# A change to a kernel

A Trainium2 kernel in Tile. Each change is traced through the code before it is run; then its result is given, and at the end why.

## The inputs

From the reference program:

~~~python
D_MODEL = 1024
BATCH = 1
SEQ = 512
DEPTH = 2
PLE_DIM = 256
Q_BLOCK = 128
RNN_WIDTH = 512
RNN_BLOCKS = 8
CONV_WIDTH = 4
LRU_C = 8.0
DSA_HEADS = 8
DSA_HEAD_DIM = 64
IDX_HEADS = 4
IDX_DIM = 64
DSA_TOPK_MAX = 256
MLA_HEADS = 16
MLA_Q_LORA = 512
MLA_KV_LORA = 256
MLA_NOPE = 64
MLA_ROPE = 32
MLA_V = 64
ROPE_BASE = 10000.0
D_FF = 4 * D_MODEL
DN_ALPHA = (2 * DEPTH) ** 0.25
DN_BETA = (8 * DEPTH) ** -0.25
LN_EPS = 1e-5
RMS_EPS = 1e-6
N_EVEN = (DEPTH + 1) // 2
N_ODD = DEPTH // 2
EVEN_SPLITS = (RNN_WIDTH, RNN_WIDTH, DSA_HEADS * DSA_HEAD_DIM, DSA_HEAD_DIM, DSA_HEAD_DIM,
               IDX_HEADS * IDX_DIM, IDX_DIM, IDX_HEADS)
EVEN_IN = sum(EVEN_SPLITS)
EVEN_MIX = RNN_WIDTH + DSA_HEADS * DSA_HEAD_DIM
MLA_DOWN = MLA_Q_LORA + MLA_KV_LORA + MLA_ROPE
MLA_MIX = MLA_HEADS * MLA_V
CTX_LEN = 256
GRID_W = 64
BLOCK = 128
WINDOW = 128
EPS = 1e-6
N_MOD = 6
D_FF_2 = 4 * D_MODEL
A_HEADS = 4
A_HEAD_DIM = D_MODEL // 8
A_WIDTH = A_HEADS * A_HEAD_DIM
B_HEADS = 8
def setup_inputs(seed=0):
    out = dict(first_inputs(seed))
    for name, value in second_inputs(seed + 1).items():
        if name != "x":
            out[name + "_2"] = value
    return out
def setup_inputs(seed=0):
    import zlib
    import numpy as np
    out = dict(_drawn_inputs(seed))
    spreads = {}
    factors = {'hy_conv_b': 6.707,
     'hy_ga_b': 8.0,
     'hy_gx_b': 8.0,
     'mla_q_norm': 8.0,
     'mla_kv_norm': 8.0,
     'norm1_g_2': 3.348,
     'mlstm_norm_g_2': 8.0,
     'swa_q_norm_g_2': 8.0,
     'swa_k_norm_g_2': 8.0,
     'swa_sink_2': 8.0,
     'c_q_norm_g_2': 8.0,
     'c_k_norm_g_2': 8.0}
    for name, (base, spread) in spreads.items():
        noise = np.random.default_rng([zlib.crc32(name.encode()), seed]).standard_normal(out[name].shape)
        drawn = base * np.exp(spread * noise) if base else spread * noise
        out[name] = __import__('jax').numpy.asarray(drawn.astype(out[name].dtype))
    for name, factor in factors.items():
        out[name] = (out[name] * factor).astype(out[name].dtype)
    return out
~~~

## The kernel

This version passes the check below. Parts that the changes do not touch are left out, as marked.

~~~python
# ... lines 1 to 5 stand in the diff
from concourse._compat import with_exitstack
F32 = mybir.dt.float32
F32R = mybir.dt.float32r
BF = mybir.dt.bfloat16
AF = mybir.ActivationFunctionType
ALU = mybir.AluOpType
PSUM = bass.MemoryType.PSUM
P = 128
D = 1024
S = 512
NT = 4
DFF = 4096
# ... lines 18 to 21 left out
class Net:
    def __init__(self, ctx, tc, a):
        self.tc, self.nc, self.a = tc, tc.nc, a
        pool = lambda **k: ctx.enter_context(tc.tile_pool(**k))
        self.cp = pool(name="const", bufs=1)
        self.rawp = pool(name="raw", bufs=2)
        self.wtp = pool(name="wt", bufs=11)
# ... lines 29 to 41 stand in the diff
        return self.rawp.tile(shape, F32, tag="raw", name=self.nm("raw"))
    def wt(self, shape):
        return self.wtp.tile(shape, F32R, tag="wt", name=self.nm("wt"))
    def xrow(self):
        return self.xp.tile([P, D], F32, tag="x", name=self.nm("x"))
    def act(self, shape, dt=F32R):
        return self.actp.tile(list(shape), dt, tag="act", name=self.nm("act"))
    def sm(self, shape, dt=F32, tag="s", bufs=8):
        return self.smp.tile(list(shape), dt, tag=tag, name=self.nm("sm"), bufs=bufs)
    def ps(self, tag, shape=(P, 512)):
        pool, bufs = self.pst[tag]
        return pool.tile(list(shape), F32, tag=tag, name=self.nm(tag), bufs=bufs)
# ... lines 54 to 63 stand in the diff
            if next(self.bg[0], None) is None:
                self.bg.pop(0)
    def drain(self):
# ... lines 67 to 74 stand in the diff
    def split(self, hi, lo, src, scale=None):
        nc = self.nc
        if scale is None:
            nc.scalar.copy(hi, src)
            nc.vector.tensor_tensor(lo, src, hi.bitcast(F32), op=ALU.subtract)
        else:
            nc.scalar.activation(hi, src, AF.Copy, scale=scale)
            nc.vector.scalar_tensor_tensor(lo, src, scale, hi.bitcast(F32), op0=ALU.mult, op1=ALU.subtract)
    def weight(self, pieces, cuts=()):
# ... lines 84 to 97 left out
        held = []
        for k0, k1, c0, c1 in parts:
            hi, lo = self.wt([P, k1 - k0, c1 - c0]), self.wt([P, k1 - k0, c1 - c0])
# ... lines 101 to 107 left out
        at.shape = (k, n)
        return at
    def mm3(self, ps, terms):
        seq = [(a, b) for a, _, b, _ in terms] + [(a, b) for a, _, _, b in terms] + [(a, b) for _, a, b, _ in terms]
        for i, (l, r) in enumerate(seq):
            self.nc.tensor.matmul(ps, lhsT=l, rhs=r, start=(i == 0), stop=(i == len(seq) - 1))
    def kview(self, w):
        return w.rearrange("(k p) n -> p k n", p=P)
    def bcast(self, t, vec):
# ... lines 117 to 123 stand in the diff
        nc = self.nc
        for g in range(nk // 4):
            ps = self.ps("tp", [P, 4, P])
            for j in range(4):
                f = c0 + (g * 4 + j) * P
                nc.tensor.transpose(ps[:, j, :], row[:, f:f + P], self.ident)
            self.split(xT[0][g][:, :, t * P:(t + 1) * P], xT[1][g][:, :, t * P:(t + 1) * P], ps)
# ... lines 131 to 134 left out
    def layer_norm(self, row, g, b):
        nc = self.nc
        st = self.sm([P, 2, 6], tag="st", bufs=4)
# ... lines 138 to 141 left out
        rs = self.sm([P, 1])
# ... lines 143 to 145 left out
    def lin_fm(self, pieces, xT, T, evac, tiles=None):
        nk, n = pieces[0].shape[1], sum(p.shape[2] for p in pieces)
        tiles = tiles or [(c, P) for c in range(0, n, P)]
        w = self.weight(pieces, [c for c, _ in tiles[1:] if c % (1024 // nk) == 0])
        for i, (c, m) in enumerate(tiles):
            ps = self.ps("mm", [P, T])
            self.mm3(ps[:m], [(*w(k, c, c + m), *self.xk(xT, k)) for k in range(nk)])
            evac(i, ps)
    def lin_tmp(self, groups, xT, nt, evac):
        ws = [self.weight(p) for p in groups]
        n = ws[0].shape[1]
        for t in range(nt):
            ps = self.ps("mm", [P, n])
            sl = slice(t * P, (t + 1) * P)
            terms = []
            for k in range(4 * len(ws)):
                xh, xl = self.xk(xT, k)
                terms.append((xh[:, sl], xl[:, sl], *ws[k // 4](k % 4, 0, n)))
            self.mm3(ps, terms)
            evac(t, ps)
    def lin_tm(self, w, xT, nt, evac, nk=8, cols=((0, 512), (512, 1024))):
# ... lines 167 to 215 stand in the diff
        nc.sync.dma_start(self.ident, a["c_ident"])
        self.mhalf = self.const([P, 1], name="mhalf")
        nc.vector.memset(self.mhalf, -0.5)
        self.tri = self.const([P, P], name="tri")
        nc.gpsimd.dma_start(self.tri, a["c_tri"])
        self.identb, self.trib = self.const([P, P], BF, name="identb"), self.const([P, P], BF, name="trib")
        nc.vector.tensor_copy(self.identb, self.ident)
        nc.vector.tensor_copy(self.trib, self.tri)
    def first_block(self):
        nc, a = self.nc, self.a
        rows = []
        self.bg.append(self.ada_all())
        for t in range(NT):
            r = self.xrow()
# ... lines 230 to 246 stand in the diff
        g1, b1 = (self.bcast(tmp(n[-1], [P, D]), a[n][i]) for n in ("ln1_g", "ln1_b"))
        pTs = [self.ple_in(i, t, tmp) for t in range(NT)]
        hT = self.new_xT()
        def ev(h, t, ps):
            z = rows[t][:, h * 512:(h + 1) * 512]
            nc.vector.scalar_tensor_tensor(z, z, ALPHA, ps, op0=ALU.mult, op1=ALU.add)
            if h == 1:
                self.layer_norm(rows[t], g1, b1)
                self.to_T(rows[t], hT, t)
        self.lin_tm(w_out, mixT, NT, ev)
        wp, wpv = [None, None], self.kview(a["ple_w_proj"][i])
        def evg(h, t, ps):
            if wp[h] is None:
                wp[h] = self.weight([wpv[:, :, h * 512:(h + 1) * 512]])
            sl = slice(h * 512, (h + 1) * 512)
            th = tmp("th", bufs=2)
            nc.scalar.activation(th, ps, AF.Tanh, scale=0.5)
            pp = self.ps("mm")
            self.mm3(pp, [(pTs[t][0][:, k, :], pTs[t][1][:, k, :], *wp[h](k, 0, 512)) for k in range(2)])
            nc.vector.scalar_tensor_tensor(th, th, 1.0, pp, op0=ALU.add, op1=ALU.mult)
# ... lines 267 to 279 stand in the diff
        nc.sync.dma_start(pr, a["p"][i, 0, t * P:(t + 1) * P, :])
        ps = self.ps("tp", [P, 2, P])
        for j in range(2):
            nc.tensor.transpose(ps[:, j, :], pr[:, j * P:(j + 1) * P], self.ident)
        pT = [tmp("pT", [P, 2, P], 8, F32R) for _ in range(2)]
        self.split(pT[0], pT[1], ps, scale=0.5)
        return pT
    def hybrid(self, xT):
        nc, a = self.nc, self.a
        wv = self.kview(a["hy_w_in"][0])
        w = lambda c0, c1: wv[:, :, c0:c1]
        mixT = [[None, None], [None, None]]
        with self.scope("hy") as base:
# ... lines 293 to 295 left out
            with self.scope("idx") as tmp:
# ... lines 297 to 299 left out
                def ev(i, ps):
                    nc.scalar.copy(ikk[0:64, :], ps[0:64])
                    nc.vector.tensor_copy(ikk[64:128, :], ps[0:64])
                    nc.scalar.copy(iwT, ps[64:68])
                self.lin_fm([w(1920, 1988)], xT, S, ev, tiles=[(0, 68)])
                pw = self.ps("tp", [P, NT, 4])
# ... lines 306 to 312 left out
                def ev(i, ps):
                    nc.scalar.copy(kk[0:64, :], ps[0:64])
                    nc.vector.tensor_copy(kk[64:128, :], ps[0:64])
                    nc.scalar.copy(vT, ps[64:128])
                self.lin_fm([w(1536, 1664)], xT, S, ev)
                pv = self.ps("tp", [P, NT, 64])
# ... lines 319 to 353 left out
        for _ in range(16):
# ... lines 355 to 363 left out
        sm, rs = self.sm([P, 1]), self.sm([P, 1])
# ... lines 365 to 370 left out
        pt = [tmp(f"pt{e}", [P, NT, 4, P]) for e in range(2)]
# ... lines 372 to 383 left out
            pp = self.ps("tp", [P, NT, P])
# ... lines 385 to 388 left out
        po = self.ps("po", [P, 4, P])
# ... lines 390 to 393 left out
        sl = slice(t * P, (t + 1) * P)
# ... lines 395 to 401 left out
        pp = self.ps("tp", [P, 32])
# ... lines 403 to 420 left out
            def ev(i, ps):
                f = 2 * c + i
                xr, y = un[:, f, :], xc[:, f, :]
                nc.scalar.copy(xr, ps)
                nc.vector.tensor_scalar(y, xr, pm[:, 12 + f:13 + f], pm[:, 16 + f:17 + f], op0=ALU.mult, op1=ALU.add)
                for j in range(3):
                    d = 3 - j
                    nc.vector.scalar_tensor_tensor(y[:, d:], xr[:, :S - d], pm[:, 4 * j + f:4 * j + f + 1], y[:, d:],
                                                   op0=ALU.mult, op1=ALU.add)
            self.lin_fm([w(c * 256, c * 256 + 256)], xT, S, ev)
        for f in range(4):
            pa, px = self.ps("mm"), self.ps("mm")
# ... lines 433 to 450 left out
            def ev(i, ps):
                f = 2 * c + i
                y, u = tmp("r"), tmp("q")
                nc.scalar.copy(y, ps)
                nc.scalar.activation(u, ps, AF.Square)
                nc.vector.tensor_scalar(u, u, 0.044715, 1.0, op0=ALU.mult, op1=ALU.add)
                nc.vector.tensor_tensor(u, u, y, op=ALU.mult)
                nc.scalar.activation(u, u, AF.Tanh, scale=GELU_C)
                nc.vector.scalar_tensor_tensor(u, u, 1.0, y, op0=ALU.add, op1=ALU.mult)
                nc.vector.scalar_tensor_tensor(av[:, f, :], u, 0.5, xc[:, f, :], op0=ALU.mult, op1=ALU.mult)
            self.lin_fm([w(512 + c * 256, 768 + c * 256)], xT, S, ev)
        mixT[0][0], mixT[1][0] = self.act([P, 4, S]), self.act([P, 4, S])
# ... lines 463 to 531 left out
            pt = self.ps("tp", [P, 3, P])
# ... lines 533 to 546 left out
            ps = self.ps("mm")
# ... lines 548 to 550 left out
        def ev(i, ps):
            if i < 2:
                for e in range(2):
                    nc.scalar.activation(q[i][0:64, e, :], ps[e * 64:e * 64 + 64], AF.Copy, scale=sc)
                return
            qr, q2 = base("qr"), base("q2")
            nc.scalar.activation(qr, ps, AF.Copy, scale=sc)
            p2 = self.ps("mm")
            nc.tensor.matmul(p2, lhsT=sw, rhs=qr, start=True, stop=True)
            nc.vector.tensor_tensor(q2, p2, rc[:, 1, :], op=ALU.mult)
            nc.vector.tensor_tensor(qr, qr, rc[:, 0, :], op=ALU.mult)
            for j in range(4):
                nc.vector.tensor_tensor(q[j // 2][64:96, j % 2, :], qr[32 * j:32 * j + 32], q2[32 * j:32 * j + 32],
                                        op=ALU.add)
        self.lin_fm([uq[:, :, g * 384:(g + 1) * 384]], cqT, S, ev)
        for t in range(NT):
            ps = self.ps("mm", [P, 256])
# ... lines 568 to 571 left out
    def mla_pair(self, j, q, kk, v, mixT, tmp):
        nc = self.nc
        po = self.ps("po")
        self.tick(3)
        for t in range(NT):
            W = (t + 1) * P
            pts = []
            for e in range(2):
# ... lines 580 to 582 left out
                mn, nl = self.sm([P, 1]), tmp("nl", bufs=3)
                nc.vector.tensor_reduce(mn, ps[:, :W], axis=mybir.AxisListType.X, op=ALU.min)
                self.softmax_neg(nl[:, :W], ps[:, :W], mn)
                pp = self.ps("tp", [P, NT, P])
                for kb in range(t + 1):
                    nc.tensor.transpose(pp[:, kb, :], nl[:, kb * P:(kb + 1) * P], self.ident)
                pt = tmp("pt", [P, NT, P], 3)
                nc.scalar.copy(pt[:, :t + 1, :], pp[:, :t + 1, :])
                pts.append(pt)
            for kb in range(t + 1):
                for e in range(2):
                    nc.tensor.matmul(po[e * 64:e * 64 + 64, t * P:W], lhsT=v[kb][:, e * 64:e * 64 + 64],
                                     rhs=pts[e][:, kb, :], start=(kb == 0), stop=(kb == t))
        self.split(mixT[0][j // 4][:, j % 4, :], mixT[1][j // 4][:, j % 4, :], po)
    def ada_start(self, tmp):
        nc, a = self.nc, self.a
# ... lines 599 to 605 stand in the diff
        nc.scalar.copy(cx, pc)
        nc.scalar.activation(th, cx, AF.Tanh, scale=0.5)
        nc.vector.tensor_scalar(th, th, 1.0, 0.5, op0=ALU.add, op1=ALU.mult)
        for v in range(2):
# ... lines 610 to 618 stand in the diff
                yield from self.ada(l, sc, md[l], tmp)
    def ada(self, l, sc, md_dram, tmp):
        nc, a = self.nc, self.a
        wv = self.kview(a["ada_w_2"][l])
        def rows(tag, v, c):
            t = tmp(tag, [P, P])
            nc.gpsimd.dma_start(t, bass.AP(tensor=v.tensor, offset=v.offset + c * 512, ap=[[P, 4], [0, 32], [1, P]]))
            return t
        gain = {2: ("norm1_g_2", 0), 3: ("norm1_g_2", 1), 8: ("norm2_g_2", 0), 9: ("norm2_g_2", 1)}
        for c in range(12):
            bi = rows("bi", a["ada_b_2"][l], c)
            ps = self.ps("ad", [P, P])
            for k0 in range(0, 8, 2):
# ... lines 632 to 637 left out
                if k0 == 2:
                    yield True
            md = tmp("md", [P, P], 2)
            nc.vector.tensor_tensor(md, ps, bi, op=ALU.add)
            if c in gain:
                n, x = gain[c]
                nc.vector.scalar_tensor_tensor(md, md, 1.0, rows("gn", a[n][l], x), op0=ALU.add, op1=ALU.mult)
# ... lines 645 to 653 stand in the diff
        sh, g = self.mod_row(tmp("sh", [P, D]), mod, v, i), self.mod_row(tmp("g", [P, D]), mod, v, i + 1)
        for t, r in enumerate(rows):
            h = tmp("h", [P, D], 2)
            ms, rs = self.sm([P, 1]), self.sm([P, 1])
            nc.scalar.activation(h, r, AF.Square, accum_out=ms)
            self.rsqrt(rs, ms, 1.0 / D, 1e-6)
            nc.vector.scalar_tensor_tensor(h, r, rs[:, 0:1], g, op0=ALU.mult, op1=ALU.mult)
            nc.vector.tensor_tensor(h, h, sh, op=ALU.add)
            self.to_T(h, xT, t)
    def gated_out(self, rows, w, mixT, mod, v, tmp):
        nc = self.nc
        gt = self.mod_row(tmp("gate", [P, D]), mod, v, 2)
        def ev(h, t, ps):
            sl = slice(h * 512, (h + 1) * 512)
            y = tmp("y", bufs=2)
# ... lines 669 to 730 stand in the diff
                with self.scope("qkv") as tmp:
                    ngk, ngq, gbias = tmp("ngk", [P, 64]), tmp("ngq", [P, 64]), tmp("gb", [P, 16])
                    self.bcast(ngk, a["swa_k_norm_g_2"][0])
                    self.bcast(ngq, a["swa_q_norm_g_2"][0])
                    nc.vector.tensor_scalar(ngq, ngq, -0.125, None, op0=ALU.mult)
                    self.bcast(gbias, a["ab_gate_b_2"][0])
                    rope = None
                    if not ctx:
                        rope = tmp("rope", [P, NT, 2, 64])
                        nc.gpsimd.dma_start(rope, a["c_rope64"])
                    def ev_gk(t, ps):
                        nc.vector.tensor_tensor(gt[:, t, :], ps[:, 0:16], gbias, op=ALU.add)
                        y = tmp("ky", [P, P], 2)
                        self.head_norm(y.rearrange("p (h d) -> p h d", d=64), ps[:, 16:144], 2, 64, ngk,
                                       rope and rope[:, t], tmp)
                        pt = self.ps("tp", [P, P])
                        nc.tensor.transpose(pt, y, self.ident)
# ... lines 748 to 764 stand in the diff
                def ev_og(t, ps):
# ... lines 766 to 775 stand in the diff
                        nc.scalar.activation(kaT[:, f, :], ps, AF.Copy, scale=128 ** -0.5)
                        pt = self.ps("tp", [P, n, P])
                        for t in range(n):
# ... lines 779 to 796 stand in the diff
        self.rsqrt(rs, ms, 1.0 / d, eps)
        y = tmp("ny", bufs=2)[:, :n]
        nc.vector.tensor_tensor(v(y), v(ps), rs[:, :, None].to_broadcast([P, nh, d]), op=ALU.mult)
        gb = g[:, None, :].to_broadcast([P, nh, d])
        split = lambda x: x if len(out.shape) == 3 else x.rearrange("p (k j) d -> p k j d", k=2)
        if rope is None:
# ... lines 803 to 812 left out
        nc.vector.tensor_tensor(out, split(v(y)), split(v(z)), op=ALU.add)
    def gates(self, gt, n, st, ml):
        nc, a = self.nc, self.a
        T = n * P
        keep = {"g": ml("g_f", [P, n, 5, 36]), "b": ml("g_b", [P, n, 5, 4]), "cw": ml("cw", [P, 8, n])}
# ... lines 818 to 834 left out
                ps = self.ps("mm", [36, T])
# ... lines 836 to 871 left out
            pc = self.ps("tp", [P, 8, n])
# ... lines 873 to 875 left out
                pt = self.ps("tp", [P, 5, 36])
# ... lines 877 to 879 left out
            pb = self.ps("tp", [P, n, 5, 4])
# ... lines 881 to 888 left out
    def mlstm(self, qaT, kaT, ktok, va, og, tk, n, st, ctx, mixT, tmp):
        nc, a = self.nc, self.a
        T = n * P
# ... lines 892 to 895 left out
        for h in range(4):
# ... lines 897 to 903 left out
            for d in range(2):
                mb = self.ps("mb", [P, T])
# ... lines 906 to 909 left out
                E = tmp("E", [P, T], 2)
# ... lines 911 to 954 left out
            ms, rs = self.sm([P, n], tag="ms"), self.sm([P, n], tag="ms")
            sq = tmp("E", [P, T], 2).rearrange("p (c t) -> p c t", t=P)
            nc.scalar.activation(sq, x, AF.Square)
            nc.vector.tensor_reduce(ms, sq, axis=mybir.AxisListType.X, op=ALU.add)
            self.rsqrt(rs, ms, 1.0 / P, 1e-6)
# ... lines 960 to 965 stand in the diff
            self.split(mixT[0][0][:, h, :], mixT[1][0][:, h, :], pt.rearrange("p c t -> p (c t)"))
    def swa(self, qbT, st, n, ctx, mixT, tmp):
        nc, a = self.nc, self.a
        K, V = st["k"], st["v"]
# ... lines 970 to 977 stand in the diff
            elif t == 0:
                pieces, m0 = [(256, 512), (0, 256)], 384
            else:
                pieces, m0 = [(0, 256), (256 + (t - 1) * P, min(768, 256 + (t + 2) * P))], 0
            keys = [k for p in pieces for k in range(p[0], p[1], P)]
            W = len(keys) * P
            po = self.ps("mm", [P, 4, P])
            for kv in range(2):
                o = slice(kv * 64, kv * 64 + 64)
                ps_ = []
                for j in range(4):
                    h = kv * 4 + j
                    ps = self.ps("s2", [P, 1024])
                    x = 0
                    for k0, k1 in pieces:
                        while k0 < k1:
                            w = min(k1 - k0, 512 - x % 512)
# ... lines 995 to 1001 stand in the diff
                    nc.scalar.activation(p[:, :W], p[:, :W], AF.Exp, bias=mn, scale=-1.0, accum_out=sm)
                    nc.scalar.activation(es, ns[:, h:h + 1], AF.Exp, bias=mn, scale=-1.0)
                    nc.vector.tensor_tensor(sm, sm, es, op=ALU.add)
# ... lines 1005 to 1015 stand in the diff
            self.split(mixT[0][1][:, :, sl], mixT[1][1][:, :, sl], po)
    def c_keys(self, rows, hT, tmp, kT, vv, rope):
        nc, a = self.nc, self.a
        wv = self.kview(a["c_w_in_2"][0])
        gk = tmp("gk", [P, P])
        self.bcast(gk, a["c_k_norm_g_2"][0])
        def ev(t, ps):
            y = tmp("ky", [P, 256], 2)
            self.head_norm(y.rearrange("p (h d) -> p h d", d=P), ps[:, 0:256], 2, P, gk, rope and rope[:, t], tmp)
            pt = self.ps("tp", [P, 2, P])
            for j in range(2):
                nc.tensor.transpose(pt[:, j, :], y[:, j * P:(j + 1) * P], self.ident)
            sl = slice(t * P, (t + 1) * P)
# ... lines 1029 to 1075 stand in the diff
        nc = self.nc
        sl = slice(t * P, (t + 1) * P)
        ps_ = []
        for j in range(4):
            ps = self.ps("s2", [P, 1024])
            qh, ql = qT[0][k][:, j, sl], qT[1][k][:, j, sl]
            for x, kT in ((0, kl[0]), (512, kc[0])):
                self.mm3(ps[:, x:x + kT[0].shape[2]], [(qh, ql, kT[0][:, k, :], kT[1][:, k, :])])
            p, mn = tmp("p", [P, 768], 5), self.sm([P, 1])
# ... lines 1085 to 1087 left out
        po = self.ps("mm")
        for i in range(6):
            pp = self.ps("tp", [P, 4, P])
# ... lines 1091 to 1134 left out
    kv = np.asarray(inp["mla_w_ukv"])[0].reshape(256, 4, 4, 2, 64)
# ... lines 1136 to 1160 left out
~~~

## The check

Each version is built for the chip and then run in the instruction-level simulator with its race detector on. The run must end, and the outputs must be finite and agree with the reference within bounds. A version can fail by a data race, a semaphore race, a deadlock, NaN or inf, wrong values, a read of memory that it has not written, or a refusal by the build. The simulator fills memory that was never written with NaN and refuses most reads of bytes that still belong to an earlier tile. Tile gives a tile its slot at its first write; tiles of one tag take their slots in the order in which the code first writes them, while other ready work may be reordered; a deadlock over slots is found when the kernel is built.

## Change 1, to the kernel above

~~~diff
--- before.py
+++ after.py
@@ -1,5 +1,6 @@
+import copy
 import math
-from contextlib import ExitStack, contextmanager
+from contextlib import ExitStack, contextmanager, nullcontext
 import concourse.bass as bass
 import concourse.tile as tile
 from concourse import mybir
@@ -29,13 +30,13 @@
         self.xp = pool(name="x", bufs=4)
         self.actp = pool(name="act", bufs=8)
         self.smp = pool(name="sm", bufs=4)
-        self.n = 0
+        self.n, self.prefix, self.side = 0, "", "left"
         self.pst = {}
         self.bg = []
         self.dram = ctx.enter_context(tc.tile_pool(name="dram", bufs=1, space=bass.MemoryType.DRAM))
     def nm(self, s):
         self.n += 1
-        return f"{s}_{self.n}"
+        return f"{self.prefix}{s}_{self.n}"
     def const(self, shape, dt=F32, name="c"):
         return self.cp.tile(shape, dt, name=self.nm(name))
     def raw(self, shape):
@@ -54,10 +55,14 @@
     @contextmanager
     def psum(self, **bufs):
         old = dict(self.pst)
-        with self.tc.tile_pool(name=self.nm("ps"), bufs=1, space=PSUM) as p:
+        with self.tc.tile_pool(name=self.nm("ps"), bufs=1, space=PSUM, side=self.side) as p:
             self.pst.update({k: (p, b) for k, b in bufs.items()})
             yield
         self.pst = old
+    def background(self):
+        b = copy.copy(self)
+        b.prefix, b.side, b.pst = "b", "right", {}
+        return b
     def tick(self, n=1):
         while n > 0 and self.bg:
             n -= 1
@@ -67,8 +72,8 @@
         while self.bg:
             self.tick()
     @contextmanager
-    def scope(self, name, side="left"):
-        with self.tc.tile_pool(name=self.nm(name), bufs=1, side=side) as p:
+    def scope(self, name):
+        with self.tc.tile_pool(name=self.nm(name), bufs=1, side=self.side) as p:
             def tile_(tag, shape=(P, 512), bufs=1, dt=F32):
                 return p.tile(list(shape), dt, tag=tag, name=self.nm(tag), bufs=bufs)
             yield tile_
@@ -117,7 +122,10 @@
         self.nc.sync.dma_start(t, bass.AP(tensor=vec.tensor, offset=vec.offset, ap=[[0, P], [1, vec.shape[0]]]))
         return t
     def new_xT(self, T=S, nk=8):
-        return [[self.act([P, 4, T]) for _ in range(nk // 4)] for _ in range(2)]
+        if 2 * T > S:
+            return [[self.act([P, 4, T]) for _ in range(nk // 4)] for _ in range(2)]
+        both = [self.act([P, 2, 4, T]) for _ in range(nk // 4)]
+        return [[b[:, i] for b in both] for i in range(2)]
     def xk(self, xT, k):
         return xT[0][k // 4][:, k % 4, :], xT[1][k // 4][:, k % 4, :]
     def to_T(self, row, xT, t, nk=8, c0=0):
@@ -167,49 +175,66 @@
         wv = self.kview(w)
         for h, (c0, c1) in enumerate(cols):
             self.lin_tmp([[wv[:, g:g + 4, c0:c1]] for g in range(0, nk, 4)], xT, nt, lambda t, ps: evac(h, t, ps))
-    def mlp(self, w1, w2, xT, T, acc, tmp):
+    def mlp(self, w1, w2, streams, acc, tmp, ch=256, pace=0):
         nc = self.nc
         w1v, w2v = self.kview(w1), self.kview(w2)
-        nh = DFF // 512
+        nk = ch // P
         def up(c):
-            hid = [self.act([P, 4, T]) for _ in range(2)]
-            def ev(base):
-                def f(i, ps):
-                    r = tmp("r", [P, T], 2)
-                    nc.scalar.activation(r, ps, AF.Relu)
-                    nc.scalar.activation(hid[0][:, base + i, :], r, AF.Square)
-                    q = tmp("q", [P, T], 2)
-                    nc.vector.tensor_tensor(q, r, r, op=ALU.mult)
-                    nc.vector.tensor_tensor(hid[1][:, base + i, :], q, hid[0][:, base + i, :].bitcast(F32), op=ALU.subtract)
-                return f
-            for s in range(2):
-                c0 = c * 512 + s * 256
-                self.lin_fm([w1v[:, :, c0:c0 + 256]], xT, T, ev(2 * s))
+            hid = []
+            for _, T in streams:
+                if T != S:
+                    x = tmp("hid", [P, 2, nk, T], 2, F32R)
+                    hid.append((x[:, 0], x[:, 1]))
+                elif nk == 2:
+                    x = self.act([P, 2, nk, T])
+                    hid.append((x[:, 0], x[:, 1]))
+                else:
+                    hid.append((self.act([P, nk, T]), self.act([P, nk, T])))
+            def ev(x, i, ps, T):
+                r, q = tmp("r", [P, T], 2), tmp("q", [P, T])
+                nc.scalar.activation(r, ps, AF.Relu)
+                hi, lo = hid[x][0][:, i, :], hid[x][1][:, i, :]
+                nc.scalar.activation(hi, r, AF.Square)
+                nc.vector.tensor_tensor(q, r, r, op=ALU.mult)
+                nc.vector.tensor_tensor(lo, q, hi.bitcast(F32), op=ALU.subtract)
+            for c0 in range(0, ch, 256):
+                w = self.weight([w1v[:, :, c * ch + c0:c * ch + c0 + 256]], [P])
+                for i in range(2):
+                    for x, (xT, T) in enumerate(streams):
+                        ps = self.ps("mm", [P, T])
+                        self.mm3(ps, [(*w(k, i * P, i * P + P), *self.xk(xT, k)) for k in range(8)])
+                        ev(x, c0 // P + i, ps, T)
+            self.tick(pace)
             return hid
         def down(c, hid):
+            wv = w2v[:, c * nk:(c + 1) * nk, :]
+            if nk == 2:
+                w = self.weight([wv], [512])
             for h in range(2):
-                w = self.weight([w2v[:, c * 4:c * 4 + 4, h * 512:(h + 1) * 512]])
-                for t in range(T // P):
-                    ps = self.ps("mm")
-                    self.mm3(ps, [(hid[0][:, k, t * P:(t + 1) * P], hid[1][:, k, t * P:(t + 1) * P],
-                                   *w(k, 0, 512)) for k in range(4)])
-                    acc(h, t, ps, c)
+                h0 = h * 512
+                if nk != 2:
+                    w, h0 = self.weight([wv[:, :, h * 512:(h + 1) * 512]]), 0
+                for x, (_, T) in enumerate(streams):
+                    for t in range(T // P):
+                        ps = self.ps("mm")
+                        sl = slice(t * P, (t + 1) * P)
+                        self.mm3(ps, [(hid[x][0][:, k, sl], hid[x][1][:, k, sl], *w(k, h0, h0 + 512)) for k in range(nk)])
+                        acc(x, h, t, ps, c)
+            self.tick(pace)
         prev = None
-        for c in range(nh):
+        for c in range(DFF // ch):
             hid = up(c)
             if prev is not None:
                 down(c - 1, prev)
             prev = hid
-        down(nh - 1, prev)
+        down(DFF // ch - 1, prev)
     def run(self, out):
         self.setup()
-        with self.psum(mm=2, s=2, tp=2, po=1, ad=1):
+        with self.psum(mm=2):
             rows = self.first_block()
-            self.drain()
-        with self.psum(mm=2, tp=2):
             self.second_block(rows)
-        for t, r in enumerate(rows):
-            self.nc.sync.dma_start(out[0, t * P:(t + 1) * P, :], r)
+            for t, r in enumerate(rows):
+                self.nc.sync.dma_start(out[0, t * P:(t + 1) * P, :], r)
     def setup(self):
         nc, a = self.nc, self.a
         self.ident = self.const([P, P], name="ident")
@@ -230,17 +255,19 @@
             nc.sync.dma_start(r, a["x"][0, t * P:(t + 1) * P, :])
             rows.append(r)
         for i in range(2):
-            xT = self.new_xT()
-            for t in range(NT):
-                self.to_T(rows[t], xT, t)
-            if i == 0:
-                mixT = self.hybrid(xT)
-                w_out = a["hy_w_out"][0]
-            else:
-                mixT = self.mla(xT)
-                w_out = a["mla_w_out"][0]
-            with self.scope("post") as tmp:
-                self.post(i, rows, mixT, w_out, tmp)
+            with self.psum(s=2, tp=2, po=1):
+                xT = self.new_xT()
+                for t in range(NT):
+                    self.to_T(rows[t], xT, t)
+                mixT = self.mla(xT) if i else self.hybrid(xT)
+            with self.scope("post") as tmp, self.psum(tp=2, mm=3):
+                hT = self.post(i, rows, mixT, a["mla_w_out" if i else "hy_w_out"][0], tmp)
+            if i:
+                self.drain()
+                self.bg.append(self.context_mixer())
+            with self.scope("mlp") as tmp:
+                self.post_mlp(i, rows, hT, tmp)
+        self.drain()
         return rows
     def post(self, i, rows, mixT, w_out, tmp):
         nc, a = self.nc, self.a
@@ -267,13 +294,17 @@
             z = rows[t][:, sl]
             nc.vector.scalar_tensor_tensor(z, z, ALPHA, th, op0=ALU.mult, op1=ALU.add)
         self.lin_tm(a["ple_w_gate"][i], hT, NT, evg)
+        return hT
+    def post_mlp(self, i, rows, hT, tmp):
+        nc, a = self.nc, self.a
         g2, b2 = (self.bcast(tmp(n[-1], [P, D]), a[n][i]) for n in ("ln2_g", "ln2_b"))
-        def acc(h, t, ps, c):
+        ch = 256 if i else 512
+        def acc(x, h, t, ps, c):
             z = rows[t][:, h * 512:(h + 1) * 512]
             nc.vector.tensor_tensor(z, z, ps, op=ALU.add)
-            if c == DFF // 512 - 1 and h == 1:
+            if c == DFF // ch - 1 and h == 1:
                 self.layer_norm(rows[t], g2, b2)
-        self.mlp(a["mlp_w1"][i], a["mlp_w2"][i], hT, S, acc, tmp)
+        self.mlp(a["mlp_w1"][i], a["mlp_w2"][i], [(hT, S)], acc, tmp, ch, 1)
     def ple_in(self, i, t, tmp):
         nc, a = self.nc, self.a
         pr = tmp("pr", [P, 256])
@@ -599,7 +630,7 @@
         cr = tmp("cr", [16, P])
         nc.gpsimd.dma_start(cr[0:8], a["c_2"][0].rearrange("(k p) -> k p", p=P))
         nc.gpsimd.dma_start(cr[8:16], a["c_ctx_2"].rearrange("(k p) -> k p", p=P))
-        pc = self.ps("tp", [P, 16])
+        pc = self.ps("ad", [P, 16])
         nc.tensor.transpose(pc, cr, self.ident[0:16, 0:16])
         cx, th, sc = tmp("cx", [P, 16]), tmp("th", [P, 16]), tmp("sc", [P, 8, 32])
         nc.gpsimd.memset(sc, 0.0)
@@ -610,9 +641,11 @@
             nc.vector.tensor_tensor(sc[:, :, v], th[:, 8 * v:8 * v + 8], cx[:, 8 * v:8 * v + 8], op=ALU.mult)
         return sc
     def ada_all(self):
+        return self.background().ada_both(self)
+    def ada_both(self, top):
         md = [self.dram.tile([2, 12, 4, P], F32, name=self.nm("mod")) for _ in range(2)]
-        self.mods = [m.rearrange("v c j n -> v (c j n)") for m in md]
-        with self.scope("ada", "right") as tmp:
+        top.mods = [m.rearrange("v c j n -> v (c j n)") for m in md]
+        with self.scope("ada") as tmp, self.psum(ad=1):
             sc = self.ada_start(tmp)
             yield True
             for l in range(2):
@@ -645,9 +678,9 @@
             for j in range(4):
                 nc.gpsimd.dma_start(md_dram[:, c, j, :], md[32 * j:32 * j + 2])
             yield True
-    def mod_row(self, t, mod, v, i):
-        src = mod[v, i * D:(i + 1) * D]
-        self.nc.gpsimd.dma_start(t, bass.AP(tensor=src.tensor, offset=src.offset, ap=[[0, P], [1, D]]))
+    def mod_row(self, t, mod, v, i, c0=0, n=D):
+        src = mod[v, i * D + c0:i * D + c0 + n]
+        self.nc.gpsimd.dma_start(t, bass.AP(tensor=src.tensor, offset=src.offset, ap=[[0, P], [1, n]]))
         return t
     def modulate(self, rows, mod, v, i, xT, tmp):
         nc = self.nc
@@ -669,62 +702,77 @@
             nc.vector.tensor_tensor(y, ps, gt[:, sl], op=ALU.mult)
             nc.vector.tensor_tensor(rows[t][:, sl], rows[t][:, sl], y, op=ALU.add)
         self.lin_tm(w, mixT, len(rows), ev)
-    def gated_mlp(self, l, rows, mod, v):
-        nc, a = self.nc, self.a
-        n = len(rows)
-        hT = self.new_xT(T=n * P)
-        with self.scope("mod") as tmp:
-            self.modulate(rows, mod, v, 3, hT, tmp)
-        with self.scope("mlp") as tmp:
-            gt = self.mod_row(tmp("gate", [P, D]), mod, v, 5)
-            ys = [tmp("ys", [P, D], n) for _ in range(n)]
-            def acc(h, t, ps, c):
+    def gated_mlp(self, l, rows, crow=None):
+        nc, a = self.nc, self.a
+        mod = self.mods[l]
+        streams, held = [], [rows] + ([crow] if crow else [])
+        with self.scope("mod") as tmp, self.psum(tp=2):
+            for v, rs in enumerate(held):
+                hT = self.new_xT(T=len(rs) * P)
+                self.modulate(rs, mod, v, 3, hT, tmp)
+                streams.append((hT, len(rs) * P))
+        ch = 256 if crow else 512
+        with self.scope("mlp") as tmp, self.psum(mm=4):
+            ys = [[tmp(f"ys{v}", [P, D], len(rs)) for _ in rs] for v, rs in enumerate(held)]
+            gt = {}
+            def acc(v, h, t, ps, c):
                 sl = slice(h * 512, (h + 1) * 512)
-                y = ys[t][:, sl]
+                y = ys[v][t][:, sl]
                 if c == 0:
                     nc.scalar.copy(y, ps)
                 else:
                     nc.vector.tensor_tensor(y, y, ps, op=ALU.add)
-                if c == DFF // 512 - 1:
-                    nc.vector.tensor_tensor(y, y, gt[:, sl], op=ALU.mult)
-                    nc.vector.tensor_tensor(rows[t][:, sl], rows[t][:, sl], y, op=ALU.add)
-            self.mlp(a["mlp_w1_2"][l], a["mlp_w2_2"][l], hT, n * P, acc, tmp)
+                if c == DFF // ch - 1:
+                    if (v, h) not in gt:
+                        gt[v, h] = self.mod_row(tmp("gate", bufs=2), mod, v, 5, h * 512, 512)
+                    nc.vector.tensor_tensor(y, y, gt[v, h], op=ALU.mult)
+                    nc.vector.tensor_tensor(held[v][t][:, sl], held[v][t][:, sl], y, op=ALU.add)
+            self.mlp(a["mlp_w1_2"][l], a["mlp_w2_2"][l], streams, acc, tmp, ch)
+    def context_mixer(self):
+        self.keep_pool = self.tc.tile_pool(name="keep", bufs=1, side="right")
+        self.keep = self.keep_pool.__enter__()
+        self.cx_dram = self.dram.tile([2, P, D], F32, name="cx")
+        return self.background().context_mix(self)
+    def context_mix(self, top):
+        nc, a = self.nc, self.a
+        keep = lambda n, shape: self.keep.tile(shape, F32, tag=n, name=n)
+        st = top.st = {"C": keep("C", [P, 8, 129]), "m": keep("m0", [36, 1]), "k": keep("kbT", [P, 256 + S]),
+                       "v": keep("vb", [P, 6, P])}
+        nc.vector.memset(st["m"], 0.0)
+        with self.psum(mm=1, tp=1):
+            yield from self.ab_layer(None, self.mods[0], 1, st, True)
     def second_block(self, rows):
         nc, a = self.nc, self.a
-        mods = self.mods
-        if True:
-            with self.scope("ckv") as keep:
-                with self.scope("cx") as cx:
-                    crow = []
-                    for t in range(2):
-                        r = cx("c", [P, D], 2)
-                        nc.sync.dma_start(r, a["ctx_2"][0, t * P:(t + 1) * P, :])
-                        crow.append(r)
-                    st = self.ab_layer(crow, mods[0], 1, None, keep)
-                    self.gated_mlp(0, crow, mods[0], 1)
-                    kv = self.c_keys_ctx(crow, mods[1], keep)
-                self.ab_layer(rows, mods[0], 0, st, keep)
-                self.gated_mlp(0, rows, mods[0], 0)
-                self.c_layer(rows, mods[1], kv)
-                self.gated_mlp(1, rows, mods[1], 0)
-    def ab_layer(self, rows, mod, v, st, keep):
-        nc, a = self.nc, self.a
-        n = len(rows)
+        for _ in self.ab_layer(rows, self.mods[0], 0, self.st, False):
+            pass
+        self.keep_pool.__exit__(None, None, None)
+        with self.scope("cx") as cx:
+            crow = self.context_rows(cx)
+            self.gated_mlp(0, rows, crow)
+            self.c_layer(rows, crow)
+        self.gated_mlp(1, rows)
+    def context_rows(self, tmp, src=None):
+        rows = []
+        for t in range(2):
+            r = tmp("c", [P, D], 2)
+            self.nc.sync.dma_start(r, self.cx_dram[t] if src is None else src[t * P:(t + 1) * P, :])
+            rows.append(r)
+        return rows
+    def ab_layer(self, rows, mod, v, st, ctx):
+        nc, a = self.nc, self.a
+        n = 2 if ctx else NT
         T = n * P
-        ctx = st is None
-        hT = self.new_xT(T=T)
-        with self.scope("mod") as tmp:
-            self.modulate(rows, mod, v, 0, hT, tmp)
-        wv = self.kview(a["ab_w_in_2"][0])
-        halves = lambda c0, c1: [[wv[:, g:g + 4, x:y] for x, y in zip(c0, c1)] for g in (0, 4)]
-        if ctx:
-            st = {"C": keep("C", [P, 8, 129]), "m": keep("m0", [36, 1]), "k": keep("kbT", [P, 256 + S]),
-                  "v": keep("vb", [P, 6, P])}
-            nc.vector.memset(st["m"], 0.0)
-        k0 = 0 if ctx else 2
-        qbT, og = self.act([P, 4, T], F32), self.act([P, n, 512], F32)
-        if True:
+        with self.psum(tp=2) if not ctx else nullcontext():
+            hT = self.new_xT(T=T)
+            with self.scope("mod") as tmp:
+                self.modulate(self.context_rows(tmp, a["ctx_2"][0]) if ctx else rows, mod, v, 0, hT, tmp)
+            yield True
+            wv = self.kview(a["ab_w_in_2"][0])
+            halves = lambda c0, c1: [[wv[:, g:g + 4, x:y] for x, y in zip(c0, c1)] for g in (0, 4)]
+            k0 = 0 if ctx else 2
             with self.scope("ml") as ml:
+                mine = lambda nm, shape: ml(nm, shape) if ctx else self.act(shape, F32)
+                qbT, og = mine("qbT", [P, 4, T]), mine("og", [P, n, 512])
                 va, ktok = ml("va", [P, n, 4, 129]), ml("ktok", [P, n, 512])
                 nc.gpsimd.memset(va[:, :, :, 128:129], 1.0)
                 gt = ml("gt", [P, n, 16])
@@ -748,17 +796,21 @@
                         nc.scalar.copy(st["k"][:, (k0 + t) * P:(k0 + t + 1) * P], pt)
                         nc.scalar.copy(st["v"][:, k0 + t, :], ps[:, 144:272])
                     self.lin_tmp(halves((2048, 2576), (2064, 2832)), hT, n, ev_gk)
+                    yield True
                     def ev_qb(t, ps):
-                        y = tmp("qy", [P, 4, 2, 64], 2)
+                        y = tmp("qy", [P, 4, 2, 64])
                         self.head_norm(y.rearrange("p j k d -> p k j d"), ps, 8, 64, ngq, rope and rope[:, t], tmp)
                         pt = self.ps("tp", [P, 4, P])
                         for j in range(4):
                             nc.tensor.transpose(pt[:, j, :], y[:, j].rearrange("p k d -> p (k d)"), self.ident)
                         nc.scalar.copy(qbT[:, :, t * P:(t + 1) * P], pt)
                     self.lin_tmp(halves((2064,), (2576,)), hT, n, ev_qb)
+                    yield True
                 tk = self.gates(gt, n, st, ml)
+                yield True
                 self.lin_tmp(halves((1024,), (1536,)), hT, n, lambda t, ps: nc.scalar.copy(
                     va[:, t, :, 0:128], ps.rearrange("p (h d) -> p h d", d=P)))
+                yield True
                 gh = ml("gh")
                 self.bcast(gh, a["mlstm_norm_g_2"][0])
                 nc.vector.tensor_scalar(gh, gh, 0.5, None, op0=ALU.mult)
@@ -766,10 +818,12 @@
                     nc.scalar.activation(og[:, t, :], ps, AF.Tanh, scale=0.5)
                     nc.vector.scalar_tensor_tensor(og[:, t, :], og[:, t, :], 1.0, gh, op0=ALU.add, op1=ALU.mult)
                 self.lin_tmp(halves((1536,), (2048,)), hT, n, ev_og)
-                qaT, kaT = self.act([P, 4, T], F32), self.act([P, 4, T], F32)
+                yield True
+                qaT, kaT = mine("qaT", [P, 4, T]), mine("kaT", [P, 4, T])
                 for c in range(2):
                     self.lin_fm([wv[:, :, c * 256:c * 256 + 256]], hT, T,
                                 lambda i, ps: nc.scalar.copy(qaT[:, 2 * c + i, :], ps))
+                    yield True
                 for c in range(2):
                     def ev_ka(i, ps):
                         f = 2 * c + i
@@ -779,18 +833,28 @@
                             nc.tensor.transpose(pt[:, t, :], kaT[:, f, t * P:(t + 1) * P], self.ident)
                         nc.scalar.copy(ktok[:, :, f * P:(f + 1) * P], pt)
                     self.lin_fm([wv[:, :, 512 + c * 256:768 + c * 256]], hT, T, ev_ka)
-                mixT = self.new_xT(T=T)
+                    yield True
+                mixT = hT if ctx else self.new_xT()
                 with self.scope("rec") as tmp, self.psum(qk=1, mb=1, ab=2):
-                    self.mlstm(qaT, kaT, ktok, va, og, tk, n, st, ctx, mixT, tmp)
-            with self.scope("swa") as tmp, self.psum(s2=2):
-                self.swa(qbT, st, n, ctx, mixT, tmp)
+                    yield from self.mlstm(qaT, kaT, ktok, va, og, tk, n, st, ctx, mixT, tmp)
+                if ctx:
+                    with self.scope("swa") as tmp, self.psum(s2=2):
+                        yield from self.swa(qbT, st, n, ctx, mixT, tmp)
+            if not ctx:
+                with self.scope("swa") as tmp, self.psum(s2=2):
+                    yield from self.swa(qbT, st, n, ctx, mixT, tmp)
         with self.scope("out") as tmp:
+            if ctx:
+                rows = self.context_rows(tmp, a["ctx_2"][0])
             self.gated_out(rows, a["ab_w_out_2"], mixT, mod, v, tmp)
-        return st
+            if ctx:
+                for t in range(n):
+                    nc.sync.dma_start(self.cx_dram[t], rows[t])
+        yield True
     def head_norm(self, out, ps, nh, d, g, rope, tmp, eps=1e-6):
         nc = self.nc
         n = nh * d
-        sq, ms, rs = tmp("sq", bufs=2)[:, :n], self.sm([P, nh], tag="ms"), self.sm([P, nh], tag="ms")
+        sq, ms, rs = tmp("sq")[:, :n], self.sm([P, nh], tag="ms"), self.sm([P, nh], tag="ms")
         v = lambda x: x.rearrange("p (h d) -> p h d", d=d)
         nc.scalar.activation(sq, ps, AF.Square)
         nc.vector.tensor_reduce(ms, v(sq), axis=mybir.AxisListType.X, op=ALU.add)
@@ -960,6 +1024,7 @@
             for c in range(n):
                 nc.vector.scalar_tensor_tensor(x[:, c, :], x[:, c, :], rs[:, c:c + 1], og[:, c, h * P:(h + 1) * P],
                                                op0=ALU.mult, op1=ALU.mult)
+            yield True
             pt = self.ps("tp", [P, n, P])
             for c in range(n):
                 nc.tensor.transpose(pt[:, c, :], x[:, c, :], self.ident)
@@ -970,8 +1035,9 @@
         ns = tmp("ns", [P, 8])
         self.bcast(ns, a["swa_sink_2"][0])
         nc.vector.tensor_scalar(ns, ns, -1.0, None, op0=ALU.mult)
-        mk = tmp("mk", [P, 896])
-        nc.gpsimd.dma_start(mk, a["c_swamask"])
+        mw = 256 if ctx else 896
+        mk = tmp("mk", [P, mw])
+        nc.gpsimd.dma_start(mk, a["c_swamask"][:, 0:mw])
         for t in range(n):
             if ctx:
                 pieces, m0 = [(0, 256)], 0
@@ -995,7 +1061,7 @@
                             nc.tensor.matmul(ps[:, x:x + w], lhsT=qbT[o, j, t * P:(t + 1) * P], rhs=K[o, k0:k0 + w],
                                              start=True, stop=True)
                             x, k0 = x + w, k0 + w
-                    p, mn = tmp("p", [P, 640], 5), self.sm([P, 1])
+                    p, mn = tmp("p", [P, 256 if ctx else 640], 5), self.sm([P, 1])
                     nc.vector.tensor_tensor_reduce(out=p[:, :W], in0=ps[:, :W], in1=mk[:, m0:m0 + W], scale=1.0,
                                                    scalar=ns[:, h:h + 1], op0=ALU.add, op1=ALU.min, accum_out=mn)
                     sm, es, rs = self.sm([P, 1]), self.sm([P, 1]), self.sm([P, 1])
@@ -1005,11 +1071,12 @@
                     nc.vector.reciprocal(rs, sm)
                     nc.vector.tensor_scalar(p[:, :W], p[:, :W], rs[:, 0:1], None, op0=ALU.mult)
                     ps_.append(p)
+                yield True
                 for i, k in enumerate(keys):
                     pp = self.ps("tp", [P, 4, P])
                     for j in range(4):
                         nc.tensor.transpose(pp[:, j, :], ps_[j][:, i * P:(i + 1) * P], self.ident)
-                    pt = tmp("pt", [P, 4, P], 3)
+                    pt = tmp("pt", [P, 4, P], 2)
                     nc.scalar.copy(pt, pp)
                     nc.tensor.matmul(po[o], lhsT=V[:, k // P, o], rhs=pt, start=(i == 0), stop=(i == len(keys) - 1))
             sl = slice(t * P, (t + 1) * P)
@@ -1029,47 +1096,43 @@
             self.split(kT[0][:, :, sl], kT[1][:, :, sl], pt)
             self.split(vv[0][:, t, :], vv[1][:, t, :], ps[:, 256:512])
         self.lin_tmp([[wv[:, g:g + 4, 1024:1536]] for g in (0, 4)], hT, len(rows), ev)
-    def c_keys_ctx(self, rows, mod, keep):
-        kT = [keep(f"ck{i}", [P, 2, 256], dt=F32R) for i in range(2)]
-        vv = [keep(f"cv{i}", [P, 2, 256], dt=F32R) for i in range(2)]
-        hT = self.new_xT(T=256)
-        with self.scope("mod") as tmp:
-            self.modulate(rows, mod, 1, 0, hT, tmp)
-        with self.scope("ckc") as tmp:
-            self.c_keys(rows, hT, tmp, kT, vv, None)
-        return kT, vv
-    def c_layer(self, rows, mod, kv):
-        nc, a = self.nc, self.a
-        hT = self.new_xT()
-        with self.scope("mod") as tmp:
-            self.modulate(rows, mod, 0, 0, hT, tmp)
-        with self.scope("c") as base:
-            kl = ([base(f"lk{i}", [P, 2, S], dt=F32R) for i in range(2)],
-                  [base(f"lv{i}", [P, NT, 256], dt=F32R) for i in range(2)])
-            with self.scope("cq") as tmp:
-                rope = tmp("rope", [P, NT, 2, P])
-                nc.gpsimd.dma_start(rope, a["c_rope128"])
-                self.c_keys(rows, hT, tmp, *kl, rope)
-                gq = tmp("gq", [P, P])
-                self.bcast(gq, a["c_q_norm_g_2"][0])
-                nc.vector.tensor_scalar(gq, gq, -(128 ** -0.5), None, op0=ALU.mult)
-                wv = self.kview(a["c_w_in_2"][0])
-                qT = self.new_xT()
-                for h in range(2):
-                    def ev(t, ps):
-                        y = tmp("qy", bufs=2)
-                        self.head_norm(y.rearrange("p (h d) -> p h d", d=P), ps, 4, P, gq, rope[:, t], tmp)
-                        pt = self.ps("tp", [P, 4, P])
-                        for j in range(4):
-                            nc.tensor.transpose(pt[:, j, :], y[:, j * P:(j + 1) * P], self.ident)
-                        sl = slice(t * P, (t + 1) * P)
-                        self.split(qT[0][h][:, :, sl], qT[1][h][:, :, sl], pt)
-                    self.lin_tmp([[wv[:, g:g + 4, h * 512:(h + 1) * 512]] for g in (0, 4)], hT, NT, ev)
-            mixT = self.new_xT()
-            with self.scope("cat") as tmp, self.psum(s2=2):
-                for t in range(NT):
-                    for k in range(2):
-                        self.c_attend(t, k, qT, kv, kl, mixT, tmp)
+    def c_layer(self, rows, crow):
+        nc, a = self.nc, self.a
+        mod = self.mods[1]
+        hTs = []
+        with self.psum(tp=2):
+            with self.scope("mod") as tmp:
+                for v, rs in ((1, crow), (0, rows)):
+                    hTs.append(self.new_xT(T=len(rs) * P))
+                    self.modulate(rs, mod, v, 0, hTs[-1], tmp)
+            with self.scope("c") as base:
+                kc, kl = (([base(f"k{i}{n}", [P, 2, n * P], dt=F32R) for i in range(2)],
+                           [base(f"v{i}{n}", [P, n, 256], dt=F32R) for i in range(2)]) for n in (2, NT))
+                with self.scope("cq") as tmp:
+                    rope = tmp("rope", [P, NT, 2, P])
+                    nc.gpsimd.dma_start(rope, a["c_rope128"])
+                    self.c_keys(crow, hTs[0], tmp, *kc, None)
+                    self.c_keys(rows, hTs[1], tmp, *kl, rope)
+                    gq = tmp("gq", [P, P])
+                    self.bcast(gq, a["c_q_norm_g_2"][0])
+                    nc.vector.tensor_scalar(gq, gq, -(128 ** -0.5), None, op0=ALU.mult)
+                    wv = self.kview(a["c_w_in_2"][0])
+                    qT = self.new_xT()
+                    for h in range(2):
+                        def ev(t, ps):
+                            y = tmp("qy", bufs=2)
+                            self.head_norm(y.rearrange("p (h d) -> p h d", d=P), ps, 4, P, gq, rope[:, t], tmp)
+                            pt = self.ps("tp", [P, 4, P])
+                            for j in range(4):
+                                nc.tensor.transpose(pt[:, j, :], y[:, j * P:(j + 1) * P], self.ident)
+                            sl = slice(t * P, (t + 1) * P)
+                            self.split(qT[0][h][:, :, sl], qT[1][h][:, :, sl], pt)
+                        self.lin_tmp([[wv[:, g:g + 4, h * 512:(h + 1) * 512]] for g in (0, 4)], hTs[1], NT, ev)
+                mixT = self.new_xT()
+                with self.scope("cat") as tmp, self.psum(s2=2):
+                    for t in range(NT):
+                        for k in range(2):
+                            self.c_attend(t, k, qT, kc, kl, mixT, tmp)
         with self.scope("out") as tmp:
             self.gated_out(rows, a["c_w_out_2"], mixT, mod, 0, tmp)
     def c_attend(self, t, k, qT, kc, kl, mixT, tmp):
~~~

### Trace

**Step 1, the hunks in order.**
- Imports and `__init__`: `copy`, `nullcontext`, `prefix`, `side`.
- `psum`, `scope`, `background`: pools open on `self.side`; a shallow copy gets side "right", prefix "b" and an empty `pst`.
- `new_xT`: for T=256, two `act` tiles `[P,2,4,T]` replace four.
- `mlp`: streams, chunk 256 or 512, `tick(pace)`.
- `run`, `first_block`, `post`, `post_mlp`: PSUM pools open per phase; the context mixer joins `bg` at i=1.
- `ada_start`, `ada_all`, `mod_row`: tag "ad", right side, column slice.
- `gated_mlp`, `context_mixer`, `second_block`, `ab_layer`: the context part becomes a generator and `cx_dram` carries its rows.
- `head_norm`, `mlstm`, `swa`: fewer buffers, yields, smaller mask.
- `c_layer`: context keys are made here.

**Step 2, PSUM banks.** The base `mm=2` takes 2 banks. In the mixers `s=2, tp=2, po=1` brings 7, and `ad=1` on the right 8. In `post`, `tp=2, mm=3` gives 2+5+1 = 8. In `post_mlp` at i=1 the `self.drain()` before the append has closed `ad`. The background then adds `mm=1, tp=1` (4), and either `qk=1, mb=1, ab=2` (8) or `s2=2` of `[P,1024]`, which is 4 KiB or two banks each (8). The foreground `ab_layer` has 2+2+4 = 8, `gated_mlp` at most 6, and `c_layer` 2+2+4 = 8. All fit exactly.

**Step 3, can one background `mm` or `tp` slot block itself?** In `swa`, `po` holds `mm`; the inner loop uses only `s2` and `tp`, and `split(..., po)` precedes the next t. In `ev_gk`, `ps` holds `mm` and `pt` holds `tp`; the copies out follow before the next trip. `ev_qb` and `ev_ka` have the same form. The last `tp` use of `mlstm` ends in `split`.
`gates` is harder: `pc`, then a looped `pt`, then `pb`, all "tp". If `pc` were still unread when `pt` is first written, and that read had to wait for `pt`, one slot would deadlock. Three lines stand between `pc` and `pt`, and `pt`'s indentation needs a loop header among them. One matmul, one copy and one header would fit, but those lines are left out. This stays open as a risk.

**Step 4, `act` slots, 8 of 8 KiB.** At i=0, `hT` holds 4 and ch=512 needs 2 per `hid`, two alive: 8. At i=1, `hT` holds 4. `hid(0)` is `act([P,2,2,512])`, one slot, so 5. The first tick writes the two context tiles, so 7, and `hid(1)` makes 8. `hid(2)` follows `down(0)`, emitted before it, and so on to `hid(15)` after `down(13)`. The context mixer takes no further `act` tile: `mine` goes to `ml`, and `mixT = hT if ctx`.
In the foreground `ab_layer`: `hT` 4, `qbT`, `og`, `qaT`, `kaT` = 8; `mixT`'s 4 come after the last `hT` read in `ev_ka`'s `lin_fm`. The joint `gated_mlp` has 4+2+1+1 = 8. In `c_layer` the tiles are 2+4, and `qT`'s 4 can reuse the context pair because `c_keys(crow, ...)` is emitted first; `mixT` follows the q projections. No slot cycle appears.

**Step 5, does `mixT = hT` overwrite live input?** Every projection reading `hT` is emitted before `mlstm`. The recurrence writes `mixT[0][0]` and `mixT[1][0]`, halves of one tile, and `swa` writes the group 1 pair. Tile orders these writes after the projection reads. `gated_out` reads only afterwards, with all four heads and both t written.

**Step 6, weights.** Can background and foreground hold `wt` across a tick? In `up`, the weight is 8×256 cut at 128: two parts, four tiles of 4 KiB. In `down`, 2×1024 is cut at 512, again four tiles. Both are fully read before `self.tick(pace)`. The largest background `lin_tmp` with plain 512 columns holds eight of 11 and finishes inside one resume. The `sm` tiles of `swa` and `mlstm` are also consumed before their yields.

**Step 7, names and state.** Who sets `mods` on the context copy? `top.mods` is set on the first ada resume, and the copy follows `drain()`. `self.keep` and `cx_dram` are set before `background()`. `top.st` goes to the foreground object before `second_block`. `bg` stays one shared list. No printed background body calls `tick`, so no generator re-enters itself there.

**Step 8, pool nesting and DRAM.** The right side holds ada alone until the drain, then `keep` with context scopes stacked on it. The final `drain()` exhausts them, and `keep_pool.__exit__` follows the foreground `ab_layer`, whose scopes are all left. `cx_dram[t]` is written for t=0,1 and read by `context_rows` through the same DRAM tile, so Tile orders write and read.

**Step 9, indices.** The context mask has W=256 and m0=0, within `mk` of 256 columns; `p` is 256 wide. `acc` in `gated_mlp` creates `gt` in the order (0,0), (1,0), (0,1), (1,1) with two buffers; the third takes a tile whose reads are already emitted. `mod_row` reads `i*D + c0`, 512 long, matching the column half. At c=0 `ys` is copied, so no unwritten sum is read. `c_attend` receives `kc` and `kl` as (k list, v list), as its printed line expects.

**Step 10, operands.** The new products run on VectorE from SBUF, with at most one PSUM input each. GpSimd work on changed lines is DMA. The Trainium skill forbids GpSimd and DMA access to PSUM; no changed line does either. Each accumulation group keeps its own bank, and the `mm3` start flag falls on its first matmul.

**Step 11, SBUF.** Known pools: raw 16, wt 44, x 16, act 64 KiB, so about 142 KiB with constants. During overlap, `post_mlp` has about 14, `keep` 10.3 and context `ml` about 28 KiB. That leaves at most about 14 of the 208 KiB for `rec`, `swa` (about 10) or `qkv` (about 10). The bodies of `rec` and `gates` are left out, so the total cannot be formed. The joint `gated_mlp` uses about 50 of roughly 65 KiB and fits.

**Step 12, weighing.** No certain fault was found. The open risks are the single background `tp` slot in the unseen lines of `gates`, and the space of `rec` during overlap. The riskiest new access is the reuse of `hT` as `mixT`, closed by `lin_fm(..., hT, T, ev_ka)` standing before `mixT = hT if ctx`. The forecast is that the version passes, with a slot deadlock or lack of space as the likeliest alternatives.

Verdict before the run: it passes the check (chance of passing: 73 in 100).

### Result

The version passed the check.

## Why change 1 passed

A near version deadlocked:

~~~text
DeadlockException: Deadlock detected!
Tile q_1750_9109 (needed by I-9112, InstTensorTensor from kernel.py::195) is waiting for a slot of tag 'q' of pool 'mlp_1724' (bufs=1); all of that tag's slots are held by q_1747_9078.
Tile act_1739_9041 (needed by I-9080, InstActivation from kernel.py::194) is waiting for a slot of tag 'act' of pool 'act' (bufs=8); all of that tag's slots are held by act_1618_8193, act_1619_8194, act_1620_8195, act_1621_8196, bact_1725_8979, bact_1726_8980, bact_1727_8981, bact_1728_8982.
[cut]
~~~

From that version to this one:

~~~diff
--- before.py
+++ after.py
@@ -123,5 +123,8 @@
         return t
     def new_xT(self, T=S, nk=8):
-        return [[self.act([P, 4, T]) for _ in range(nk // 4)] for _ in range(2)]
+        if 2 * T > S:
+            return [[self.act([P, 4, T]) for _ in range(nk // 4)] for _ in range(2)]
+        both = [self.act([P, 2, 4, T]) for _ in range(nk // 4)]
+        return [[b[:, i] for b in both] for i in range(2)]
     def xk(self, xT, k):
         return xT[0][k // 4][:, k % 4, :], xT[1][k // 4][:, k % 4, :]
@@ -832,5 +835,5 @@
                     self.lin_fm([wv[:, :, 512 + c * 256:768 + c * 256]], hT, T, ev_ka)
                     yield True
-                mixT = self.new_xT(T=T)
+                mixT = hT if ctx else self.new_xT()
                 with self.scope("rec") as tmp, self.psum(qk=1, mb=1, ab=2):
                     yield from self.mlstm(qaT, kaT, ktok, va, og, tk, n, st, ctx, mixT, tmp)
~~~

The change could most easily have broken on the eight slots of tag `act`, while the context mixer runs in the background of `post_mlp` at i=1. The rule comes from the message and the pool code: a first write to an `act` tile waits until one of `bufs=8` slots is free.

In the passing version `hT` holds four slots and `hid(0)` one, since `nk == 2` gives `x = self.act([P, 2, nk, T])`. The tick then writes the context `hT`, which is two tiles because `both = [self.act([P, 2, 4, T]) for _ in range(nk // 4)]`: seven. `hid(1)` is the eighth. `mixT = hT if ctx else self.new_xT()` keeps the background from asking for more.

The near version lacks both lines. Its `new_xT` makes four context tiles. The message shows it: `act_1618` to `act_1621` (four, likely the foreground `hT`) and `bact_1725` to `bact_1728` hold all eight, and `act_1739`, needed by an InstActivation, likely the `AF.Square` write into `hid`, finds none. The wait for tag `q` likely follows from that blocked write, as `q` has one buffer. The near version's `mixT = self.new_xT(T=T)` would have asked for four more while its `hT` slots might still be held (not run).

The trace in hindsight. The forecast was right. Step 4 decided it: 4 + 1 + 2 + 1 = 8, with `mixT = hT if ctx` keeping the background at two; step 5 closed the overwrite that this reuse risks.

One claim in step 2 is false: "All fit exactly" stands beside "`gated_mlp` at most 6". Recounted, the joint `gated_mlp` uses 2 + 4 = 6 of 8 banks, so that phase has two spare; the other listed sums do reach 8.

Step 10 is too broad where it says "Each accumulation group keeps its own bank". In `swa`, `po = self.ps("mm", [P, 4, P])` is one bank, and the groups of both `kv` values accumulate in it through `po[o]`. They are kept apart because `o` puts them on partitions 0-63 and 64-127, which are different quadrants. Step 11 also gives `keep` as 10.3 KiB; its four tiles come to about 10.0 KiB, which does not change the conclusion.

Step 3 left `gates` open on left-out lines, and step 11 left the space of `rec` and `gates` open for the same reason, with a partly estimated sum. The pass settles both for the build: no slot cycle and no lack of space. It settles nothing about the chip.

To carry over. When a generator is interleaved with a loop that draws on the same tile tag, count the slots both hold across each tick, including tiles the generator keeps between resumes, against that tag's `bufs`.
